# A change to a kernel

A Trainium2 kernel in Tile. Each change is traced through the code before it is run; then its result is given, and at the end why.

## The inputs

From the reference program:

~~~python
D_MODEL = 1024
BATCH = 1
SEQ = 512
DEPTH = 2
N_MIXERS = 2
N_SSD = (DEPTH + 1) // 2
N_GMLP = DEPTH // 2
SSD_EXPAND = 2
SSD_INNER = SSD_EXPAND * D_MODEL
SSD_HEADDIM = 64
SSD_HEADS = SSD_INNER // SSD_HEADDIM
SSD_GROUPS = 8
SSD_STATE = 128
SSD_CONV_DIM = SSD_INNER + 2 * SSD_GROUPS * SSD_STATE
SSD_IN_DIM = 2 * SSD_INNER + 2 * SSD_GROUPS * SSD_STATE + SSD_HEADS
CONV_K = 4
CHUNK = 128
DT_MIN = 0.001
DT_MAX = 0.1
GMLP_INNER = 2 * D_MODEL
GMLP_GROUPS = 16
GMLP_GROUP_DIM = GMLP_INNER // GMLP_GROUPS
GMLP_CHUNK = 128
FFN_DIM = int(math.ceil((8 * D_MODEL / 3) / 256) * 256)
PLE_DIM = 256
RMS_EPS = 1e-6
LN_EPS = 1e-5
kernel_name = 'hybrid_ssd_gmlp_trunk'
_first_inputs = setup_inputs
_narrow_inputs = setup_inputs
~~~

The reference program's inputs, by name, type and shape:

~~~text
x: float32 [1, 512, 1024]
p: float32 [2, 1, 512, 256]
norm_mix: float32 [2, 1024]
norm_ffn: float32 [2, 1024]
ssd_w_in: float32 [1, 1024, 6176]
ssd_conv_w: float32 [1, 4, 4096]
ssd_conv_b: float32 [1, 4096]
ssd_dt_bias: float32 [1, 32]
ssd_a_log: float32 [1, 32]
ssd_d: float32 [1, 32]
ssd_norm_w: float32 [1, 2048]
ssd_w_out: float32 [1, 2048, 1024]
gmlp_w_in: float32 [1, 1024, 4096]
gmlp_b_in: float32 [1, 4096]
gmlp_ln_w: float32 [1, 2048]
gmlp_ln_b: float32 [1, 2048]
gmlp_w_s: float32 [1, 16, 128, 128]
gmlp_b_s: float32 [1, 16, 128]
gmlp_w_out: float32 [1, 2048, 1024]
ffn_w_gate: float32 [2, 1024, 2816]
ffn_w_up: float32 [2, 1024, 2816]
ffn_w_down: float32 [2, 2816, 1024]
ple_w_proj: float32 [2, 256, 1024]
ple_norm: float32 [2, 1024]
ple_gate_norm: float32 [2, 1024]
ple_w_gate: float32 [2, 1024, 1024]
final_norm: float32 [1024]
~~~

## The kernel

This version passes the check below. Lines that stand in the diff are not repeated here, as marked.

~~~python
from contextlib import ExitStack
import concourse.bass as bass
import concourse.tile as tile
from concourse import mybir
from concourse.masks import make_identity
from concourse._compat import with_exitstack
F32 = mybir.dt.float32
F32R = mybir.dt.float32r
AF = mybir.ActivationFunctionType
ALU = mybir.AluOpType
P = 128
S = 512
DM = 1024
KD = DM // P
FF = 2816
NCH = 4
SI = 2048
RMS_EPS = 1e-6
LN_EPS = 1e-5
PRI = 400
def f32(ap):
    return ap.bitcast(F32)
class Weights:
    def __init__(self, tc, raw_pool, hl_pool, ahead=2):
        self.tc, self.nc, self.raw_pool, self.hl_pool, self.ahead = tc, tc.nc, raw_pool, hl_pool, ahead
        self.raws, self.units = [], []
        self.loaded = self.split = self.taken = 0
        self.tiles = {}
    def add(self, dmas, views):
        r = len(self.raws)
        self.raws.append([dmas, None])
        for v in views:
            self.units.append((r, v))
    def _load(self, r):
        while self.loaded <= min(r, len(self.raws) - 1):
            raw = self.raw_pool.tile([P, 2048], F32, tag="wraw", name=f"wraw{self.loaded}")
            for dst, src in self.raws[self.loaded][0]:
                self.nc.sync.dma_start(out=dst(raw), in_=src)
            self.raws[self.loaded][1] = raw
            self.loaded += 1
    def _split(self, i):
        nc = self.nc
        while self.split <= min(i, len(self.units) - 1):
            n = self.split
            r, view = self.units[n]
            self._load(r + 1)
            src = view(self.raws[r][1])
            a, b = src.shape[1], src.shape[2]
            hi = self.hl_pool.tile([P, 1024], F32R, tag="whi", name=f"whi{n}")
            lo = self.hl_pool.tile([P, 1024], F32R, tag="wlo", name=f"wlo{n}")
            hi = hi[:, : a * b].rearrange("p (a b) -> p a b", b=b)
            lo = lo[:, : a * b].rearrange("p (a b) -> p a b", b=b)
            nc.scalar.activation(hi, src, AF.Copy)
            nc.vector.tensor_tensor(lo, src, f32(hi), op=ALU.subtract)
            self.tiles[n] = (hi, lo)
            self.split += 1
    def get(self, n=1):
        i = self.taken
        with self.tc.high_priority(offset=PRI):
            self._split(i + max(n, self.ahead))
        self.taken += n
        return [self.tiles.pop(i + j) for j in range(n)]
@with_exitstack
def trunk(ctx: ExitStack, tc: tile.TileContext, x, p, norm_mix, norm_ffn, ssd_w_in, ssd_conv_w,
          ssd_conv_b, ssd_dt_bias, ssd_a_log, ssd_d, ssd_norm_w, ssd_w_out, gmlp_w_in, gmlp_b_in,
          gmlp_ln_w, gmlp_ln_b, gmlp_w_s, gmlp_b_s, gmlp_w_out, ffn_w_gate, ffn_w_up, ffn_w_down,
          ple_w_proj, ple_norm, ple_gate_norm, ple_w_gate, final_norm, out):
    nc = tc.nc
    act = nc.scalar.activation
    tt = nc.vector.tensor_tensor
    stt = nc.vector.scalar_tensor_tensor
    mm = nc.tensor.matmul
    cp = ctx.enter_context(tc.tile_pool(name="cp", bufs=1))
    hp = ctx.enter_context(tc.tile_pool(name="hp", bufs=1))
# ... lines 75 to 85 stand in the diff
        return hp.tile([P, S], dt, tag=tag, name=f"{tag}_{next(names)}")
    sets = ["x", "g"]
    def xslot(k):
# ... lines 89 to 98 stand in the diff
        W.add([(lambda t, kb=kb, cols=cols: t[:, : kb * cols].rearrange("p (k n) -> p k n", n=cols),
                v[:, :, col : col + cols])],
              [lambda t, kb=kb, cols=cols, m=m: t[:, : kb * cols].rearrange("p (k n) -> p k n", n=cols)
               [:, :, m * P : (m + 1) * P] for m in range(cols // P)])
    def add_proj(i):
        v = ple_w_proj[i].rearrange("(k p) n -> p k n", p=P)
        W.add([(lambda t: t.rearrange("p (k n) -> p k n", n=DM), v)],
              [lambda t, m=m: t.rearrange("p (k n) -> p k n", n=DM)[:, :, m * S : (m + 1) * S] for m in range(2)])
    def add_rows(src, row, kb):
        v = src[row * P : (row + kb) * P].rearrange("(k p) n -> p k n", p=P)
        W.add([(lambda t: t.rearrange("p (k n) -> p k n", n=DM), v)],
              [lambda t, m=m: t.rearrange("p (k n) -> p k n", n=DM)[:, :, m * S : (m + 1) * S] for m in range(2)])
    w_in0 = ssd_w_in[0]
    w_in0v = w_in0.rearrange("(k p) n -> p k n", p=P)
    def add_ffn(i):
        for part in FFN_PARTS:
            if i and part[0] == 8:
                add_proj(1)
            for j in range(part[0], part[1], 2):
                add_cols(ffn_w_gate[i], j * P, KD, 256)
                add_cols(ffn_w_up[i], j * P, KD, 256)
            kb = part[1] - part[0]
# ... lines 121 to 142 stand in the diff
    add_ffn(0)
    for m in range(4):
        add_cols(ple_w_gate[0], m * 256, KD, 256)
    for n in range(4):
        for h2 in range(2):
            v = gmlp_w_in[0][h2 * 512 : (h2 + 1) * 512, 2048 + n * 512 : 2048 + (n + 1) * 512]
            W.add([(lambda t: t.rearrange("p (k n) -> p k n", n=512), v.rearrange("(k p) n -> p k n", p=P))],
                  [lambda t, m=m: t.rearrange("p (k n) -> p k n", n=512)[:, 2 * m : 2 * m + 2] for m in range(2)])
    for half in range(2):
        for j in range(4):
            add_cols(gmlp_w_in[0], half * 1024 + j * 256, KD, 256)
        for m in range(4):
            add_cols(gmlp_w_out[0][half * 1024 : (half + 1) * 1024], m * 256, 8, 256)
    add_ffn(1)
    for m in range(4):
        add_cols(ple_w_gate[1], m * 256, KD, 256)
    ident = cp.tile([P, P], F32, name="ident")
    make_identity(nc, ident)
    ones = cp.tile([P, P], F32, name="ones")
    nc.vector.memset(ones, 1.0)
    U = cp.tile([P, P], F32, name="U")
    nc.gpsimd.memset(U, 1.0)
    nc.gpsimd.affine_select(out=U, in_=U, pattern=[[1, P]], compare_op=ALU.is_ge, fill=0.0, base=0, channel_multiplier=-1)
    Lm = work("yt")[:, :P]
    nc.gpsimd.memset(Lm, 1.0)
    nc.gpsimd.affine_select(out=Lm, in_=Lm, pattern=[[-1, P]], compare_op=ALU.is_gt, fill=0.0, base=0, channel_multiplier=1)
    Lr = cp.tile([P, P], F32R, name="Lr")
    nc.vector.tensor_copy(Lr, Lm)
    eps6 = cp.tile([P, 1], F32, name="eps6")
    nc.vector.memset(eps6, RMS_EPS)
    eps5 = cp.tile([P, 1], F32, name="eps5")
    nc.vector.memset(eps5, LN_EPS)
    rowN, rowA, rowB, rowC = work("rlo")[:, :P], work("Btok")[:, :P], work("cbm")[:, :P], work("prev")[:, :P]
    nc.scalar.dma_start(out=rowN[:16], in_=norm_mix.rearrange("i (b q) -> (i b) q", q=P))
    x_tok = []
    for c in range(NCH):
        a, b = slot(f"gh{2 * c}"), slot(f"gh{2 * c + 1}")
        nc.sync.dma_start(out=a, in_=x[0, c * P : (c + 1) * P, :S])
        nc.sync.dma_start(out=b, in_=x[0, c * P : (c + 1) * P, S:])
        x_tok.append((a, b))
    W._load(0)
    q = nc.gpsimd
    q.dma_start(out=rowA, in_=ssd_conv_w[0].rearrange("j (b q) -> (j b) q", q=P))
    nc.vector.memset(rowB[:32], 0.0)
    for dst, src in (((16, 32), norm_ffn.rearrange("i (b q) -> (i b) q", q=P)),
                     ((32, 64), ssd_conv_b[0].rearrange("(b q) -> b q", q=P)),
                     ((64, 80), ssd_norm_w[0].rearrange("(b q) -> b q", q=P)),
                     ((80, 96), ple_norm.rearrange("i (b q) -> (i b) q", q=P)),
                     ((112, 128), ple_gate_norm.rearrange("i (b q) -> (i b) q", q=P))):
        q.dma_start(out=rowB[dst[0] : dst[1]], in_=src)
    d2 = cp.tile([P, 2], F32, name="d2")
    q.dma_start(out=d2[96:112], in_=ssd_d[0].rearrange("(b h) -> b h", h=2))
    nc.gpsimd.tensor_copy(rowB[96:112].rearrange("b (h e) -> b h e", e=64),
                          d2[96:112].unsqueeze(2).to_broadcast([16, 2, 64]))
    dtb = cp.tile([P, 32], F32, name="dtb")
    alog = cp.tile([P, 32], F32, name="alog")
    q.dma_start(out=dtb, in_=ssd_dt_bias.partition_broadcast(P).rearrange("q o h -> q (o h)"))
    q.dma_start(out=alog, in_=ssd_a_log.partition_broadcast(P).rearrange("q o h -> q (o h)"))
    for dst, src in (((0, 8), final_norm.rearrange("(b q) -> b q", q=P)),
                     ((8, 24), gmlp_b_in[0, 0:2048].rearrange("(b q) -> b q", q=P)),
                     ((24, 40), gmlp_ln_w[0].rearrange("(b q) -> b q", q=P)),
                     ((40, 56), gmlp_ln_b[0].rearrange("(b q) -> b q", q=P))):
        q.dma_start(out=rowC[dst[0] : dst[1]], in_=src)
    p_tok = [None, None]
    def load_p(i):
        t = [work("u"), work("u")]
        for j in range(2):
            nc.scalar.dma_start(
                out=t[j].rearrange("q (c d) -> q c d", d=256),
                in_=p[i, 0, j * 256 : (j + 1) * 256].rearrange("(c q) d -> q c d", q=P))
        p_tok[i] = t
    def tr(ps, src):
        nc.tensor.transpose(ps, src, ident)
    pcols = cp.tile([P, 4, P], F32, name="pcols")
    def mm3(ps, wh, wl, xh, xl, start, stop):
        mm(ps, wl, xh, start=start, stop=False)
        mm(ps, wh, xl, start=False, stop=False)
        mm(ps, wh, xh, start=False, stop=stop)
    def split(src, hi, lo):
        act(hi, src, AF.Copy)
        tt(lo, src, f32(hi), op=ALU.subtract)
    def rstd_bcast(ps, eps):
        rs = work("rs")
        act(rs, ps, AF.Sqrt, bias=eps)
# ... lines 227 to 236 stand in the diff
            nc.vector.tensor_copy(t, ps)
            h_, l_ = work("lm", F32R), work("xdt", F32R)
            split(t, h_, l_)
            ph.append(h_)
            pl.append(l_)
        E, accum = [], None
        for m2 in range(2):
# ... lines 244 to 250 stand in the diff
                act(e, ps, AF.Identity, scale=pcol(80 + i * 8 + m))
                accum = sq_accum(ps, accum, m)
                E.append(e)
        rs = stat(accum, eps6)
        for m in range(8):
            nc.gpsimd.tensor_tensor(E[m], E[m], rs, op=ALU.mult)
        return E
    def sq_accum(src, accum, k, scale=1.0 / 32):
        sq = work("sq")
        act(sq, src, AF.Square, scale=scale)
        if accum is None:
            return sq
# ... lines 263 to 269 stand in the diff
        return pcols[:, 1, n : n + 1]
    def pcolC(n):
        return pcols[:, 2, n : n + 1]
# ... lines 273 to 279 stand in the diff
    Xh, Xl = [None] * KD, [None] * KD
    ss = cp.tile([P, NCH], F32, name="ss")
    ss2 = cp.tile([P, NCH, 2], F32, name="ss2")
    for c in range(NCH):
        for hf in range(2):
            dump = work("u")
            act(dump, x_tok[c][hf], AF.Square, scale=1.0 / 32, accum_out=ss2[:, c, hf : hf + 1])
    tt(ss, ss2[:, :, 0], ss2[:, :, 1], op=ALU.add)
    rtok = cp.tile([P, NCH], F32, name="rtok")
    act(rtok, ss, AF.Sqrt, bias=eps6)
    nc.vector.reciprocal(rtok, rtok)
# ... lines 291 to 303 stand in the diff
        act(H[k], ps, AF.Copy)
        t = work("acc")
        stt(t, H[k], pcolN(k), rs, op0=ALU.mult, op1=ALU.mult)
        Xh[k], Xl[k] = xslot(k)
        act(Xh[k], t, AF.Copy)
        (nc.gpsimd if k % 2 else nc.vector).tensor_tensor(Xl[k], t, f32(Xh[k]), op=ALU.subtract)
    to_columns(0, rowA, P)
    to_columns(1, rowB, P)
    to_columns(2, rowC, 56)
    class Norm:
        def __init__(self, col, tok=None, swap=False):
            self.col, self.tok, self.accum = col, tok, None
            if swap:
                nonlocal Xh, Xl
                Xh, Xl = [None] * KD, [None] * KD
                sets.reverse()
        def block(self, k):
            w = self.col(k)
            Xh[k], Xl[k] = xslot(k)
            act(Xh[k], H[k], AF.Identity, scale=w)
            stt(Xl[k], H[k], w, f32(Xh[k]), op0=ALU.mult, op1=ALU.subtract)
            self.accum = sq_accum(H[k], self.accum, k)
            if k == KD - 1:
                if self.tok is not None:
# ... lines 328 to 344 stand in the diff
            for ps in pss:
                evac(m, ps)
                m += 1
    def conv_silu(b, ps, dst):
        a = work("acc")
        act(a, ps, AF.Identity, scale=pcols[:, 0, 96 + b : 97 + b], bias=pcol(32 + b))
        for j in (2, 1, 0):
            d = 3 - j
            stt(a[:, d:], ps[:, : S - d], pcols[:, 0, j * 32 + b : j * 32 + b + 1], a[:, d:], op0=ALU.mult, op1=ALU.add)
        act(dst, a, AF.Silu)
    GH, GL = [None] * KD, [None] * KD
    grp = {}
    def in_proj(g):
        d = {"xs": [], "zs": []}
        grp[g] = d
        def bc(m, ps):
            t = work("CT" if m else "BT")
            conv_silu((24 if m else 16) + g, ps, t)
            d["C" if m else "B"] = t
        def xs(m, ps):
            t = work("xsT")
            conv_silu(2 * g + m, ps, t)
            d["xs"].append(t)
        def z(m, ps):
# ... lines 369 to 460 stand in the diff
            GH[k], GL[k] = gslot(k)
            stt(us[b], us[b], pcol(64 + 2 * g + b), rs, op0=ALU.mult, op1=ALU.mult)
# ... lines 463 to 472 stand in the diff
        return cp.tile([P, NCH, 32], F32, name=name)
    tmp = work("xdd").rearrange("q (n c h) -> q n c h", c=NCH, h=32)
    v, e_, s_, s2 = (tmp[:, n] for n in range(4))
    dt, da = ct("dt"), ct("da")
    tt(v, ps_dt[:, :P].rearrange("q (c h) -> q c h", h=32), dtb.unsqueeze(1).to_broadcast([P, NCH, 32]), op=ALU.add)
    act(s_, v, AF.Abs)
    act(e_, s_, AF.Exp, scale=-1.0)
    nc.vector.tensor_scalar_add(s_, e_, 2.0)
    nc.vector.reciprocal(s_, s_)
    tt(s_, s_, e_, op=ALU.mult)
    tt(s2, s_, s_, op=ALU.mult)
    nc.vector.tensor_scalar(dt, s2, 2.0 / 17, 2.0 / 15, op0=ALU.mult, op1=ALU.add)
    for n in (13, 11, 9, 7, 5, 3, 1):
        tt(dt, dt, s2, op=ALU.mult)
        nc.vector.tensor_scalar_add(dt, dt, 2.0 / n)
    tt(dt, dt, s_, op=ALU.mult)
    stt(dt, v, 0.0, dt, op0=ALU.max, op1=ALU.add)
    act(alog, alog, AF.Exp)
    stt(da, dt, -1.0, alog.unsqueeze(1).to_broadcast([P, NCH, 32]), op0=ALU.mult, op1=ALU.mult)
    dal = cp.tile([P, NCH, 32], F32, name="dal")
    dar = cp.tile([P, NCH, 32], F32R, name="dar")
# ... lines 494 to 521 stand in the diff
                after(m)
    nf = Norm(lambda k: pcol(16 + k))
    last_rows(nf.block)
    def ffn(norm, after, between=None):
        rs = norm.rs
        for pi, (b0, b1) in enumerate(FFN_PARTS):
            if pi == 1 and between is not None:
                between()
            for j in range(b0, b1, 2):
                gate = [None, None]
                def on_gate(m, ps):
                    a = work("acc")
                    tt(a, ps, rs, op=ALU.mult)
                    s = work("zs")
                    act(s, a, AF.Silu)
                    nc.gpsimd.tensor_tensor(s, s, rs, op=ALU.mult)
                    gate[m] = s
                def on_up(m, ps):
                    k = j - b0 + m
                    t = work("xsT")
                    tt(t, ps, gate[m], op=ALU.mult)
                    GH[k], GL[k] = gslot(k)
                    split(t, GH[k], GL[k])
                gemm(2, KD, Xh, Xl, on_gate, outer=2 if j == 0 else 0)
                gemm(2, KD, Xh, Xl, on_up)
            def on_down(m, ps, last=pi == 2):
                add_h(m, ps)
                if last:
                    after(m)
            gemm(8, b1 - b0, GH, GL, on_down, outer=2)
    def ple_gate(norm, xh, xl, E, after):
        rs = norm.rs
        def on(m, ps):
            a = work("acc")
            tt(a, ps, rs, op=ALU.mult)
            s = work("zs")
            act(s, a, AF.Sigmoid)
            nc.gpsimd.tensor_tensor(s, s, E[m], op=ALU.mult)
            tt(H[m], H[m], s, op=ALU.add)
            after(m)
        gemm(8, KD, xh, xl, on, outer=2)
    npg = Norm(lambda k: pcol(112 + k))
    ffn(nf, npg.block)
    xh, xl = Xh, Xl
# ... lines 566 to 588 stand in the diff
            stt(bsb[j][:, sl], ps[:, sl], pcolC(40 + 4 * j + gg), bsb[j][:, sl], op0=ALU.mult, op1=ALU.add)
    rs = nm1.rs
    V = [[None] * 4 for _ in range(NCH)]
# ... lines 592 to 598 stand in the diff
                k = 2 * kk + k2
                for c in range(NCH):
                    sl = slice(c * P, (c + 1) * P)
                    mm3(pss[c], Xh[k][:, sl], Xl[k][:, sl], wh[:, k2], wl[:, k2], k == 0, k == KD - 1)
        for c in range(NCH):
            t = work("acc")
            stt(t, pss[c], rtok1[:, c, 0:1], binb[n], op0=ALU.mult, op1=ALU.add)
            V[c][n] = slot(f"e{4 * n + c}") if n < 2 else work("zs" if n == 2 else "xsT")
            act(V[c][n], t, AF.Gelu)
            nc.vector.bn_stats(stats[:, c, n], V[c][n])
    for c in range(NCH):
        nc.vector.bn_aggr(mv[:, c], stats[:, c].rearrange("q a b -> q (a b)"))
    sd = cp.tile([P, NCH], F32, name="sd")
    act(sd, mv[:, :, 1], AF.Sqrt, bias=eps5)
    nc.vector.reciprocal(sd, sd)
    for n in range(4):
        for c in range(NCH):
            nc.vector.tensor_scalar(V[c][n], V[c][n], mv[:, c, 0:1], sd[:, c : c + 1], op0=ALU.subtract, op1=ALU.mult)
    nf1 = Norm(lambda k: pcol(24 + k))
    for half in range(2):
        def on_u(m, ps):
            g = half * 8 + m
            j, gg = g // 4, g % 4
            a = work("acc")
# ... lines 623 to 629 stand in the diff
            stt(mx.rearrange("d (c t) -> d c t", t=P), pm.rearrange("d (c t) -> d c t", t=P), pcolC(24 + g),
                bsb[j][:, gg * P : (gg + 1) * P].unsqueeze(1).to_broadcast([P, NCH, P]), op0=ALU.mult, op1=ALU.add)
            nc.gpsimd.tensor_tensor(mx, mx, uu, op=ALU.mult)
            GH[m], GL[m] = gslot(m)
            split(mx, GH[m], GL[m])
        gemm(8, KD, Xh, Xl, on_u)
        def on_out(m, ps):
            add_h(m, ps)
            if half:
                nf1.block(m)
        gemm(8, 8, GH, GL, on_out, outer=2)
    npg1 = Norm(lambda k: pcol(120 + k))
    load_p(1)
    ffn(nf1, npg1.block, lambda: E.__setitem__(slice(None), ple_embed(1)))
    fin = {"accum": None}
    HW = [None] * KD
    def last(m):
        fin["accum"] = sq_accum(H[m], fin["accum"], m)
        HW[m] = slot(f"xl{m}")
        act(HW[m], H[m], AF.Identity, scale=pcolC(m))
    ple_gate(npg1, Xh, Xl, E, last)
    rtok2 = cp.tile([P, NCH, 2], F32, name="rtok2")
# ... lines 652 to 658 stand in the diff
            if hf:
                act(o, ps, AF.Identity, scale=rtok2[:, c, 0:1])
            else:
                nc.vector.tensor_scalar_mul(o, ps, rtok2[:, c, 0:1])
            (nc.sync if hf else nc.scalar).dma_start(out=out[0, c * P : (c + 1) * P, hf * S : (hf + 1) * S], in_=o)
_INS = ['x', 'p', 'norm_mix', 'norm_ffn', 'ssd_w_in', 'ssd_conv_w', 'ssd_conv_b', 'ssd_dt_bias',
        'ssd_a_log', 'ssd_d', 'ssd_norm_w', 'ssd_w_out', 'gmlp_w_in', 'gmlp_b_in', 'gmlp_ln_w',
        'gmlp_ln_b', 'gmlp_w_s', 'gmlp_b_s', 'gmlp_w_out', 'ffn_w_gate', 'ffn_w_up', 'ffn_w_down',
        'ple_w_proj', 'ple_norm', 'ple_gate_norm', 'ple_w_gate', 'final_norm']
_OUTS = [((1, 512, 1024), 'float32')]
def kernel(**inputs):
    import numpy as _np
    import concourse.bacc as _bacc
    import concourse.tile as _tile
    from concourse import mybir as _mybir
    from concourse.bass_utils import run_bass_kernel_spmd as _run
    nc = _bacc.Bacc("TRN2", target_bir_lowering=False, num_devices=1)
    arrays, args = {}, []
    for name in _INS:
        a = _np.ascontiguousarray(inputs[name])
        arrays[f"in_{name}_dram"] = a
        args.append(nc.dram_tensor(f"in_{name}_dram", a.shape, _mybir.dt.from_np(a.dtype), kind="ExternalInput").ap())
    for i, (shape, dtype) in enumerate(_OUTS):
        dt = _mybir.dt.from_np(_np.dtype(dtype))
        args.append(nc.dram_tensor(f"out_{i}_dram", shape, dt, kind="ExternalOutput").ap())
    with _tile.TileContext(nc) as tc:
        trunk(tc, *args)
    r = _run(nc, [arrays], core_ids=[0])
    got = tuple(r.results[0][f"out_{i}_dram"] for i in range(len(_OUTS)))
    return got[0]
~~~

## The check

Each version is built for the chip and then run in the instruction-level simulator with its race detector on. The run must end, and the outputs must be finite and agree with the reference within bounds. A version can fail by a data race, a semaphore race, a deadlock, NaN or inf, wrong values, a read of memory that it has not written, or a refusal by the build. The simulator fills memory that was never written with NaN and refuses most reads of bytes that still belong to an earlier tile. Tile gives a tile its slot at its first write; tiles of one tag take their slots in the order in which the code first writes them, while other ready work may be reordered; a deadlock over slots is found when the kernel is built.

## Change 1, to the kernel above

~~~diff
--- before.py
+++ after.py
@@ -75,11 +75,10 @@
     raw_pool = ctx.enter_context(tc.tile_pool(name="wr", bufs=2))
     hl_pool = ctx.enter_context(tc.tile_pool(name="wh", bufs=3))
     wk = ctx.enter_context(tc.tile_pool(name="wk", bufs=1))
-    ps_mm = ctx.enter_context(tc.tile_pool(name="ps_mm", bufs=4, space=bass.MemoryType.PSUM))
-    ps_sm = ctx.enter_context(tc.tile_pool(name="ps_sm", bufs=4, space=bass.MemoryType.PSUM))
+    psp = ctx.enter_context(tc.tile_pool(name="psp", bufs=8, space=bass.MemoryType.PSUM))
     names = iter(range(10**6))
-    BUFS = {"zs": 4, "acc": 2, "xsT": 4, "BT": 1, "CT": 1, "Btok": 1, "xdt": 2, "xdd": 2,
-            "prev": 2, "rhi": 1, "rlo": 1, "lm": 2, "cbm": 1, "yt": 1, "u": 2, "sq": 2, "rs": 2}
+    BUFS = {"zs": 4, "acc": 2, "xsT": 4, "BT": 1, "CT": 2, "Btok": 1, "xdt": 2, "xdd": 1,
+            "prev": 1, "x3": 1, "rhi": 1, "rlo": 1, "lm": 2, "cbm": 1, "yt": 1, "u": 2, "sq": 2, "rs": 2}
     def work(tag, dt=F32):
         return wk.tile([P, S], dt, tag=tag, name=f"{tag}_{next(names)}", bufs=BUFS[tag])
     def slot(tag, dt=F32):
@@ -89,10 +88,8 @@
         return slot(f"{sets[0]}h{k}", F32R), slot(f"{sets[0]}l{k}", F32R)
     def gslot(k):
         return slot(f"{sets[1]}h{k}", F32R), slot(f"{sets[1]}l{k}", F32R)
-    def psmm():
-        return ps_mm.tile([P, S], F32, tag="mm", name=f"mm_{next(names)}")
-    def pssm():
-        return ps_sm.tile([P, S], F32, tag="sm", name=f"sm_{next(names)}")
+    def bank():
+        return psp.tile([P, S], F32, tag="ps", name=f"ps_{next(names)}")
     W = Weights(tc, raw_pool, hl_pool)
     def add_cols(src, col, kb, cols, units=None):
         v = src.rearrange("(k p) n -> p k n", p=P)
@@ -121,22 +118,24 @@
             for m in range(4):
                 add_cols(ffn_w_down[i][part[0] * P : part[1] * P], m * 256, kb, 256)
     FFN_PARTS = ((0, 8), (8, 16), (16, 22))
+    def add_dt():
+        v128 = lambda t: t[:, :1024].rearrange("p (k n) -> p k n", n=P)
+        W.add([(lambda t: v128(t)[:, :, :32], w_in0v[:, :, 6144:6176]),
+               (lambda t: v128(t)[:, :, 32:], w_in0v[:, :, 6048:6144])], [v128])
     def add_group(g):
         W.add([(lambda t: t.rearrange("p (k n) -> p k n", n=256)[:, :, :P], w_in0v[:, :, 4096 + g * P : 4096 + (g + 1) * P]),
                (lambda t: t.rearrange("p (k n) -> p k n", n=256)[:, :, P:], w_in0v[:, :, 5120 + g * P : 5120 + (g + 1) * P])],
               [lambda t, m=m: t.rearrange("p (k n) -> p k n", n=256)[:, :, m * P : (m + 1) * P] for m in range(2)])
+        if g == 0:
+            add_dt()
+        if g == 5:
+            for m in range(4):
+                add_cols(ssd_w_out[0][0:1024], m * 256, 8, 256)
         add_cols(w_in0, 2048 + g * 256, KD, 256)
         add_cols(w_in0, g * 256, KD, 256)
     for g in range(8):
         add_group(g)
-        if g == 0:
-            v128 = lambda t: t[:, :1024].rearrange("p (k n) -> p k n", n=P)
-            W.add([(lambda t: v128(t)[:, :, :32], w_in0v[:, :, 6144:6176]),
-                   (lambda t: v128(t)[:, :, 32:], w_in0v[:, :, 6048:6144])], [v128])
-            add_proj(0)
-        if g == 4:
-            for m in range(4):
-                add_cols(ssd_w_out[0][0:1024], m * 256, 8, 256)
+    add_proj(0)
     for m in range(4):
         add_cols(ssd_w_out[0][1024:1792], m * 256, 6, 256)
     add_rows(ssd_w_out[0], 14, 2)
@@ -227,10 +226,10 @@
         nc.vector.reciprocal(rs, rs)
         return rs
     def ple_embed(i):
-        load_ps = pssm()
+        load_ps = bank()
         ph, pl = [], []
         for kb in range(2):
-            ps = pssm() if kb else load_ps
+            ps = bank() if kb else load_ps
             for c in range(NCH):
                 tr(ps[:, c * P : (c + 1) * P], p_tok[i][c // 2][:, (c % 2) * 256 + kb * P : (c % 2) * 256 + (kb + 1) * P])
             t = work("acc")
@@ -244,7 +243,7 @@
             (wh, wl), = W.get()
             for mi in range(4):
                 m = m2 * 4 + mi
-                ps = psmm()
+                ps = bank()
                 for k in range(2):
                     mm3(ps, wh[:, k, mi * P : (mi + 1) * P], wl[:, k, mi * P : (mi + 1) * P], ph[k], pl[k], k == 0, k == 1)
                 e = slot(f"e{m}")
@@ -263,7 +262,7 @@
         nc.gpsimd.tensor_tensor(sq, sq, accum, op=ALU.add)
         return sq
     def stat(accum, eps):
-        ps = pssm()
+        ps = bank()
         mm(ps, ones, accum, start=True, stop=True)
         return rstd_bcast(ps, eps)
     def pcol(n):
@@ -273,7 +272,7 @@
     def pcolN(n):
         return pcols[:, 3, n : n + 1]
     def to_columns(j, rows, n):
-        ps = pssm()
+        ps = bank()
         nc.tensor.transpose(ps[:, :n], rows[:n], ident[:n, :n])
         nc.vector.tensor_copy(pcols[:, j, :n], ps[:, :n])
     H = [None] * KD
@@ -291,13 +290,13 @@
     diag = work("xdd")
     for c in range(NCH):
         nc.vector.tensor_scalar_mul(diag[:, c * P : (c + 1) * P], ident, rtok[:, c : c + 1])
-    ps = pssm()
+    ps = bank()
     mm(ps, ones, diag, start=True, stop=True)
     rs = work("rs")
     act(rs, ps, AF.Copy)
     to_columns(3, rowN, 16)
     for k in range(KD):
-        ps = pssm()
+        ps = bank()
         for c in range(NCH):
             tr(ps[:, c * P : (c + 1) * P], x_tok[c][k // 4][:, (k % 4) * P : (k % 4 + 1) * P])
         H[k] = slot(f"h{k}")
@@ -328,17 +327,19 @@
                     rstd_tok(self.accum, self.tok)
                 self.rs = stat(self.accum, eps6)
     def rstd_tok(accum, dst):
-        ps = pssm()
+        ps = bank()
         for c in range(NCH):
             mm(ps[:, 2 * c : 2 * c + 2], accum[:, c * P : (c + 1) * P], ones[:, :2], start=True, stop=True)
         act(dst.rearrange("q c o -> q (c o)"), ps[:, : 2 * NCH], AF.Sqrt, bias=eps6)
         nc.vector.reciprocal(dst, dst)
-    def gemm(n, KB, hi, lo, evac, outer=0):
+    def gemm(n, KB, hi, lo, evac, outer=0, before=None):
         m = 0
         while m < n:
             cnt = outer if m == 0 and outer > 1 else 1
             us = W.get(cnt)
-            pss = [psmm() for _ in range(cnt)]
+            if before is not None:
+                before()
+            pss = [bank() for _ in range(cnt)]
             for k in range(KB):
                 for (wh, wl), ps in zip(us, pss):
                     mm3(ps, wh[:, k], wl[:, k], hi[k], lo[k], k == 0, k == KB - 1)
@@ -369,92 +370,110 @@
             t = work("zs")
             act(t, ps, AF.Silu)
             d["zs"].append(t)
-        gemm(2, KD, Xh, Xl, bc, outer=2 if g == 0 else 0)
-        gemm(2, KD, Xh, Xl, xs)
-        gemm(2, KD, Xh, Xl, z)
+        return bc, xs, z
     def hb(t, g, c0, c1):
         return t[:, c0:c1, 4 * g : 4 * g + 4].unsqueeze(3).to_broadcast([P, c1 - c0, 4, 64])
+    def v3(t):
+        return t.rearrange("q (h e) -> q h e", e=64)
+    def v4(t):
+        return t.rearrange("q (c h e) -> q c h e", h=4, e=64)
+    def hc(t, g, c, n=64):
+        return t[:, c, 4 * g : 4 * g + 4].unsqueeze(2).to_broadcast([P, 4, n])
     def ssd(g):
         d = grp.pop(g)
         BT, CT, xsT, zs = d["B"], d["C"], d["xs"], d["zs"]
-        ps = pssm()
-        for c in range(NCH):
-            sl = slice(c * P, (c + 1) * P)
-            mm(ps[:, sl], BT[:, sl], CT[:, sl], start=True, stop=True)
-        cbm = work("cbm")
-        tt(cbm.rearrange("q (c l) -> q c l", l=P), ps.rearrange("q (c l) -> q c l", l=P),
-           U.unsqueeze(1).to_broadcast([P, NCH, P]), op=ALU.mult)
-        ps = pssm()
-        for c in range(NCH):
-            sl = slice(c * P, (c + 1) * P)
-            tr(ps[:, sl], BT[:, sl])
-        Btok = work("Btok")
-        act(Btok, ps, AF.Copy)
-        xdt, xdd = [], []
-        for c2 in range(2):
-            ps = pssm()
-            for cc in range(2):
-                c = 2 * c2 + cc
-                for b in range(2):
-                    tr(ps[:, cc * 256 + b * P : cc * 256 + (b + 1) * P], xsT[b][:, c * P : (c + 1) * P])
-            t = work("xdt")
-            tt(t.rearrange("q (c h e) -> q c h e", h=4, e=64), ps.rearrange("q (c h e) -> q c h e", h=4, e=64),
-               hb(dt, g, 2 * c2, 2 * c2 + 2), op=ALU.mult)
-            xdt.append(t)
-        for c2 in range(2):
-            n = 2 - c2
-            t = work("xdd")
-            nc.gpsimd.tensor_tensor(t[:, : n * 256].rearrange("q (c h e) -> q c h e", h=4, e=64),
-                                    xdt[c2][:, : n * 256].rearrange("q (c h e) -> q c h e", h=4, e=64),
-                                    hb(dec, g, 2 * c2, 2 * c2 + n), op=ALU.mult)
-            xdd.append(t)
-        pst = [pssm(), pssm()]
-        for c in range(3):
-            o = (c % 2) * 256
-            mm(pst[c // 2][:, o : o + 256], Btok[:, c * P : (c + 1) * P], xdd[c // 2][:, o : o + 256], start=True, stop=True)
-        pv = [work("prev"), work("prev")]
-        prev = [pv[0][:, :256], pv[0][:, 256:], pv[1][:, :256]]
-        nc.vector.tensor_copy(prev[0], pst[0][:, :256])
-        for c in (1, 2):
-            v3 = lambda t: t.rearrange("q (h e) -> q h e", e=64)
-            nc.gpsimd.tensor_tensor(v3(prev[c]), v3(prev[c - 1]),
-                                    cd[:, c, 4 * g : 4 * g + 4].unsqueeze(2).to_broadcast([P, 4, 64]), op=ALU.mult)
-            tt(prev[c], prev[c], pst[c // 2][:, (c % 2) * 256 : (c % 2 + 1) * 256], op=ALU.add)
-        psy = None
-        psT = [pssm(), pssm()]
-        for c in range(NCH):
+        sl = [slice(c * P, (c + 1) * P) for c in range(NCH)]
+        segs = {}
+        def seg(c):
             rh, rl = work("rhi", F32R), work("rlo", F32R)
-            for r, src in ((rh, dah), (rl, dal)):
+            for r, src in ((rl, dal), (rh, dah)):
                 nc.gpsimd.tensor_tensor(r.rearrange("q (h l) -> q h l", l=P), U.unsqueeze(1).to_broadcast([P, 4, P]),
-                                        src[:, c, 4 * g : 4 * g + 4].unsqueeze(2).to_broadcast([P, 4, P]), op=ALU.mult)
-            ps = pssm()
+                                        hc(src, g, c, P), op=ALU.mult)
+            ps = bank()
             mm(ps, Lr, rl, start=True, stop=False)
             mm(ps, Lr, rh, start=False, stop=True)
             lm = work("lm")
             act(lm, ps, AF.Exp)
-            nc.vector.tensor_tensor(lm.rearrange("q (h l) -> q h l", l=P), lm.rearrange("q (h l) -> q h l", l=P),
-                                    cbm[:, c * P : (c + 1) * P].unsqueeze(1).to_broadcast([P, 4, P]), op=ALU.mult)
-            psy = pssm()
+            l3 = lm.rearrange("q (h l) -> q h l", l=P)
+            tt(l3, l3, cbm[:, sl[c]].unsqueeze(1).to_broadcast([P, 4, P]), op=ALU.mult)
+            segs[c] = lm
+        def y(c, yt):
+            lm = segs.pop(c)
+            psy = bank()
             for hh in range(4):
                 mm(psy[:, hh * 64 : (hh + 1) * 64], lm[:, hh * P : (hh + 1) * P],
                    xdt[c // 2][:, (c % 2) * 256 + hh * 64 : (c % 2) * 256 + (hh + 1) * 64], start=True, stop=True)
-            yt = work("yt")
             if c == 0:
-                nc.vector.tensor_copy(yt[:, :256], psy[:, :256])
+                nc.vector.tensor_copy(yt, psy[:, :256])
             else:
-                mm(psy[:, 256:], CT[:, c * P : (c + 1) * P], prev[c - 1], start=True, stop=True)
-                v3 = lambda t: t.rearrange("q (h e) -> q h e", e=64)
-                tt(v3(yt[:, :256]), v3(psy[:, 256:]), ecs[:, c, 4 * g : 4 * g + 4].unsqueeze(2).to_broadcast([P, 4, 64]), op=ALU.mult)
-                tt(yt[:, :256], yt[:, :256], psy[:, :256], op=ALU.add)
+                mm(psy[:, 256:], CT[:, sl[c]], prev[c - 1], start=True, stop=True)
+                tt(v3(yt), v3(psy[:, 256:]), hc(ecs, g, c), op=ALU.mult)
+                tt(yt, yt, psy[:, :256], op=ALU.add)
+        us = []
+        def tail(c2, yt):
+            ps = bank()
+            for cc in range(2):
+                for b in range(2):
+                    tr(ps[:, b * 256 + cc * P : b * 256 + (cc + 1) * P], yt[:, cc * 256 + b * P : cc * 256 + (b + 1) * P])
             for b in range(2):
-                tr(psT[b][:, c * P : (c + 1) * P], yt[:, b * P : (b + 1) * P])
-        us, accum = [], None
-        for b in range(2):
-            u = work("u")
-            stt(u, xsT[b], pcol(96 + 2 * g + b), psT[b], op0=ALU.mult, op1=ALU.add)
-            tt(u, u, zs[b], op=ALU.mult)
-            accum = sq_accum(u, accum, b, scale=1.0 / 16)
-            us.append(u)
+                if c2 == 0:
+                    us.append(work("u"))
+                o = us[b][:, c2 * 256 : (c2 + 1) * 256]
+                stt(o, xsT[b][:, c2 * 256 : (c2 + 1) * 256], pcol(96 + 2 * g + b), ps[:, b * 256 : (b + 1) * 256],
+                    op0=ALU.mult, op1=ALU.add)
+                tt(o, o, zs[b][:, c2 * 256 : (c2 + 1) * 256], op=ALU.mult)
+        ps = bank()
+        for c in range(NCH):
+            mm(ps[:, sl[c]], BT[:, sl[c]], CT[:, sl[c]], start=True, stop=True)
+        cbm = work("cbm")
+        tt(cbm.rearrange("q (c l) -> q c l", l=P), ps.rearrange("q (c l) -> q c l", l=P),
+           U.unsqueeze(1).to_broadcast([P, NCH, P]), op=ALU.mult)
+        ps = bank()
+        for c in range(NCH):
+            tr(ps[:, sl[c]], BT[:, sl[c]])
+        Btok = work("Btok")
+        act(Btok, ps, AF.Copy)
+        xdt = []
+        for c2 in range(2):
+            ps = bank()
+            for cc in range(2):
+                for b in range(2):
+                    tr(ps[:, cc * 256 + b * P : cc * 256 + (b + 1) * P], xsT[b][:, sl[2 * c2 + cc]])
+            t = work("xdt")
+            tt(v4(t), v4(ps), hb(dt, g, 2 * c2, 2 * c2 + 2), op=ALU.mult)
+            xdt.append(t)
+        x01, p01, x3 = work("xdd"), work("prev"), work("x3")
+        nc.gpsimd.tensor_tensor(v4(x01), v4(xdt[0]), hb(dec, g, 0, 2), op=ALU.mult)
+        nc.gpsimd.tensor_tensor(v3(x3[:, :256]), v3(xdt[1][:, :256]), hc(dec, g, 2), op=ALU.mult)
+        xdd = [x01[:, :256], x01[:, 256:], x3[:, :256]]
+        prev = [p01[:, :256], p01[:, 256:], x3[:, 256:]]
+        yield
+        seg(0)
+        seg(1)
+        yield
+        pst = [bank(), bank()]
+        for c in range(3):
+            mm(pst[c // 2][:, (c % 2) * 256 : (c % 2 + 1) * 256], Btok[:, sl[c]], xdd[c], start=True, stop=True)
+        nc.vector.tensor_copy(prev[0], pst[0][:, :256])
+        for c in (1, 2):
+            nc.gpsimd.tensor_tensor(v3(prev[c]), v3(prev[c - 1]), hc(cd, g, c), op=ALU.mult)
+            tt(prev[c], prev[c], pst[c // 2][:, (c % 2) * 256 : (c % 2 + 1) * 256], op=ALU.add)
+        yt = work("yt")
+        y(0, yt[:, :256])
+        seg(2)
+        yield
+        y(1, yt[:, 256:])
+        seg(3)
+        yield
+        tail(0, yt)
+        yt = work("yt")
+        y(2, yt[:, :256])
+        yield
+        y(3, yt[:, 256:])
+        yield
+        tail(1, yt)
+        accum = sq_accum(us[1], sq_accum(us[0], None, 0, scale=1.0 / 16), 1, scale=1.0 / 16)
+        yield
         rs = stat(accum, eps5)
         for b in range(2):
             k = 2 * (g % 4) + b
@@ -463,10 +482,11 @@
             split(us[b], GH[k], GL[k])
     def add_h(m, ps):
         tt(H[m], H[m], ps, op=ALU.add)
-    in_proj(0)
+    bc, xs, z = in_proj(0)
+    gemm(2, KD, Xh, Xl, bc, outer=2)
     dtT = work("lm")
     gemm(1, KD, Xh, Xl, lambda m, ps: nc.vector.tensor_copy(dtT[:32], ps[:32]))
-    ps_dt = pssm()
+    ps_dt = bank()
     for c in range(NCH):
         nc.tensor.transpose(ps_dt[:, c * 32 : (c + 1) * 32], dtT[:32, c * P : (c + 1) * P], ident[:32, :32])
     def ct(name):
@@ -494,28 +514,42 @@
     act(dar, da, AF.Copy)
     dah = f32(dar)
     tt(dal, da, dah, op=ALU.subtract)
+    gemm(2, KD, Xh, Xl, xs)
     ecs, dec, cd = ct("ecs"), ct("dec"), ct("cd")
-    ps = pssm()
+    ps = bank()
     daf = da.rearrange("q c h -> q (c h)")
     for j, mat in enumerate((U, f32(Lr), ones)):
         mm(ps[:, j * P : (j + 1) * P], mat, daf, start=True, stop=True)
     for j, dst in enumerate((ecs, dec, cd)):
         act(dst.rearrange("q c h -> q (c h)"), ps[:, j * P : (j + 1) * P], AF.Exp)
+    running = []
+    def step():
+        for gen in list(running):
+            try:
+                next(gen)
+            except StopIteration:
+                running.remove(gen)
+    for g in range(8):
+        if g:
+            bc, xs, z = in_proj(g)
+            gemm(2, KD, Xh, Xl, bc, before=step)
+            if g == 5:
+                gemm(8, 8, GH, GL, add_h)
+            gemm(2, KD, Xh, Xl, xs, before=step)
+        gemm(1, KD, Xh, Xl, z, before=step)
+        running.append(ssd(g))
+        gemm(1, KD, Xh, Xl, lambda m, ps: z(1, ps), before=step)
     load_p(0)
+    step()
     E = ple_embed(0)
-    for g in range(8):
-        if g == 4:
-            gemm(8, 8, GH, GL, add_h)
-        ssd(g)
-        if g < 7:
-            in_proj(g + 1)
-    gemm(8, 6, GH, GL, add_h)
+    gemm(8, 6, GH, GL, add_h, before=step)
+    assert not running
     def last_rows(after):
         for m2 in range(2):
             (wh, wl), = W.get()
             for mi in range(4):
                 m = m2 * 4 + mi
-                ps = psmm()
+                ps = bank()
                 for k in range(2):
                     mm3(ps, wh[:, k, mi * P : (mi + 1) * P], wl[:, k, mi * P : (mi + 1) * P], GH[6 + k], GL[6 + k], k == 0, k == 1)
                 add_h(m, ps)
@@ -566,23 +600,23 @@
     rtok1 = cp.tile([P, NCH, 2], F32, name="rtok1")
     nm1 = Norm(lambda k: pcolN(8 + k), tok=rtok1, swap=True)
     ple_gate(npg, xh, xl, E, nm1.block)
-    bsb = [work("prev"), work("prev"), work("lm"), work("lm")]
+    bsb = [work("prev"), work("CT"), work("lm"), work("lm")]
     for j in range(4):
         nc.scalar.dma_start(out=bsb[j].rearrange("q (g t) -> q g t", t=P),
                             in_=gmlp_b_s[0, 4 * j : 4 * j + 4].partition_broadcast(P))
-    binb = [work("xdt"), work("xdt"), work("xdd"), work("xdd")]
+    binb = [work("xdt"), work("xdt"), work("xdd"), work("x3")]
     for j in range(4):
         nc.scalar.dma_start(out=binb[j], in_=gmlp_b_in[0, 2048 + j * S : 2048 + (j + 1) * S].partition_broadcast(P))
     wsT = [work("rhi"), work("rlo"), work("cbm"), work("Btok")]
     for j in range(4):
         w = work("zs")
         nc.scalar.dma_start(out=w.rearrange("t (g s) -> t g s", s=P), in_=gmlp_w_s[0, 4 * j : 4 * j + 4].rearrange("g t s -> t g s"))
-        ps = pssm()
+        ps = bank()
         for gg in range(4):
             tr(ps[:, gg * P : (gg + 1) * P], w[:, gg * P : (gg + 1) * P])
         tt(wsT[j].rearrange("s (g t) -> s g t", t=P), ps.rearrange("s (g t) -> s g t", t=P),
            U.unsqueeze(1).to_broadcast([P, 4, P]), op=ALU.mult)
-        ps = pssm()
+        ps = bank()
         mm(ps, ones, wsT[j], start=True, stop=True)
         for gg in range(4):
             sl = slice(gg * P, (gg + 1) * P)
@@ -592,7 +626,7 @@
     stats = cp.tile([P, NCH, 4, 6], F32, name="stats")
     mv = cp.tile([P, NCH, 2], F32, name="mv")
     for n in range(4):
-        pss = [psmm() for _ in range(NCH)]
+        pss = [bank() for _ in range(NCH)]
         for kk in range(4):
             (wh, wl), = W.get()
             for k2 in range(2):
@@ -623,7 +657,7 @@
             tt(a, ps, rs, op=ALU.mult)
             uu = work("u")
             act(uu, a, AF.Gelu, bias=pcolC(8 + g))
-            pm = pssm()
+            pm = bank()
             for c in range(NCH):
                 mm(pm[:, c * P : (c + 1) * P], V[c][j][:, gg * P : (gg + 1) * P], wsT[j][:, gg * P : (gg + 1) * P], start=True, stop=True)
             mx = work("BT" if m % 2 else "CT")
@@ -652,7 +686,7 @@
     rstd_tok(fin["accum"], rtok2)
     for c in range(NCH):
         for hf in range(2):
-            ps = pssm() if hf else psmm()
+            ps = bank() if hf else bank()
             for kk in range(4):
                 tr(ps[:, kk * P : (kk + 1) * P], HW[4 * hf + kk][:, c * P : (c + 1) * P])
             o = slot(f"xh{2 * c + hf}")
~~~

### Trace

1. The diff, in order.
- Pools: `ps_mm` (4) and `ps_sm` (4) become `psp`, 8 PSUM slots under one tag `ps`. `BUFS`: CT 1→2, xdd 2→1, prev 2→1, new x3 with 1.
- `psmm`/`pssm` become `bank`.
- Weight list: `add_dt` moves inside `add_group(0)`, the first output block moves inside `add_group(5)`, and `add_proj(0)` moves behind all groups.
- `ple_embed`, `stat`, `to_columns`, `diag`, `rstd_tok` and the x transposes: only the PSUM name changes.
- `gemm` gains `before`, called after `W.get` and before the banks are named.
- `in_proj` returns its evacuators. `ssd` becomes a generator with seven yields and different tiles for xdd, prev, yt and u.
- The group 0 start is split. `running`/`step` drive the generators; `load_p(0)`, a `step()` and `ple_embed(0)` follow the loop.
- gMLP staging: bsb takes prev, CT, lm, lm; binb takes xdt, xdt, xdd, x3. The other edits are PSUM names.

2. Space. CT +1, xdd −1, prev −1, x3 +1: the net is zero tiles of 2 KiB per partition. PSUM is 8 × 2 KiB = 16 KiB, the full size the Trainium skill's PSUM page gives. No growth.

3. Do weight units still match the gets? Group 0: 2 bc units, 1 dt, 2 xs, 2 z. The code takes `outer=2`, then 1, then 2, then 1+1. Group 5: 2 bc, then 4 raws × 2 = 8 units, and `gemm(8, 8, GH, GL, add_h)` stands between bc and xs. After group 7: 2 proj units for the two gets in `ple_embed`, then 8 units with kb=6, then the rows. They match.

4. Generator stages, cut at the yields. A: cbm, Btok, two xdt, x01, x3. B: `seg(0)`, `seg(1)`. C: states, `y(0)`, `seg(2)`. D: `y(1)`, `seg(3)`. E: `tail(0)`, `y(2)`. F: `y(3)`. G: `tail(1)` and the squares. H: `stat`, then GH/GL.
   Group 0: stage A runs in the `before` of its second z gemm. `zs` is the same list object as `d["zs"]`, so `zs[1]`, appended afterwards, exists by `tail(0)` in E.

5. Trips for g ≥ 1, with p = g−1: bc0 runs H(p−1), B(p); bc1 runs C(p); xs0 D(p); xs1 E(p); z0 F(p); z1 G(p), A(g). For g=5, H(3) runs in bc0, so GH[6], GH[7] exist before the 8-block gemm. H(4), which overwrites slots 0 and 1, runs in trip 6. The order closes.

6. Slots within the loop.
- BT (1): BT(p) is last read in A(p), before BT(g) is written at bc0.
- CT (2): CT(p) is read until `y(3)` in F(p), while CT(g) is written at bc1. Two slots suffice.
- xsT and zs (4 each): two of p and two of g; those of p−1 ended in G(p−1).
- xdt, cbm, Btok, xdd, prev, x3: last reads are no later than F(p), ahead of A(g). The third state lives in `x3[:, 256:]`, written in C and read in F.
- lm (2): `y(0)` precedes `seg(2)` and `y(1)` precedes `seg(3)`.
- u (2): us(p) starts in E(p), and us(p−1) ended in H(p−1) at bc0 of the same trip.
- rlo and rhi have one slot each; rl is written first in each segment, and the tags are separate.
The steady state has no slot cycle.

7. Bytes read before written? `p01` gets `prev[0]` by the copy from `pst[0]`, then `prev[1]`, before `y(1)` and `y(2)`. Each yt half is written by `y` before `tail` transposes it. `tail` fills all 512 columns of its bank (b × cc × 128). Columns 256: of `pst[1]` are neither written nor read. Nothing unwritten is read.

8. The end of the loop. Trip 7's last step runs G(6) and A(7), so `running` = [6, 7]. Then `load_p(0)` names two u tiles while us(6) still holds both u slots until H(6). Is that a deadlock? H(6) needs only rs, a bank and GH/GL slots, nothing from the p tiles. The scheduler may place H(6) ahead of the waiting DMAs. This one alone resolves.

9. The explicit `step()` runs H(6) and B(7). B(7) writes lm(7,0) and lm(7,1), filling both lm slots. Their readers are `y(0)` in C(7) and `y(1)` in D(7). Both xdt slots hold xdt(7,0) and xdt(7,1), written in A(7); `y(0)`, `y(1)` read the first and `y(2)`, `y(3)` the second. C(7) and later run only in `gemm(8, 6, GH, GL, add_h, before=step)`, after `E = ple_embed(0)`.

10. `ple_embed(0)` does `h_, l_ = work("lm", F32R), work("xdt", F32R)` for kb=0 and kb=1: two lm and two xdt tiles. All four are operands of `mm3(..., ph[k], pl[k], k == 0, k == 1)` for all eight m, so they are released only after those products. Can reordering rescue this, as in step 8?
- The second l_ needs a second xdt slot; if it is that of xdt(7,1), its release requires `y(2)` and `y(3)`.
- `y(2)` reads lm(7,2), which `seg(2)` writes in C(7). In the lm tag this tile comes after both h_ tiles, since first writes keep code order.
- Even if `y(0)` and `y(1)` are pulled forward and free both lm slots, the two h_ tiles take them. lm(7,2) then waits for an h_ release.
- An h_ release needs the E products, which need both l_ tiles.
The likely circle is: second l_ → xdt(7,1) release → `y(2)` → lm(7,2) → h_ release → E products → second l_. Every edge is a data read or a slot with a fixed count of 2.

11. There is a second, shorter circle through PSUM. Every bank has tag `ps`, so `y(0)`'s psy is first written after ple_embed's E banks. The E banks need h_ in lm, and the first h_ needs lm(7,0) or lm(7,1) released. Those releases need psy of `y(0)` or `y(1)`, which come behind the E banks. So even the pull-forward allowed in step 10 is barred. The old code ran `ple_embed(0)` before `ssd(0)`, when no lm or xdt tile of a group was live.

12. Remaining places. `gemm(8, 6, ...)` calls `before` eight times; six finish C..H of group 7, so `assert not running` holds while tracing. It reads GH[0..5], set by H(4) to H(6); `last_rows` reads GH[6], GH[7] from H(7). In the gMLP staging, bsb[1] holds one CT slot and mx uses the other for odd... the code reads `"BT" if m % 2 else "CT"`, so even m rotates through the remaining CT slot. binb on xdd and x3 has one live tile in each. The later `ple_embed(1)` has no generator around it; whether binb's xdt tiles are done by then follows from their last read in the V loop, earlier in code. These close.

13. Weighing. No operand rule, race or unwritten read precedes the scheduling stage. Tracing should finish in Python, and slot assignment should then find no runnable instruction once `ple_embed(0)`'s splits wait on lm and xdt while group 7 stands after stage B. The circle of step 11 holds on every schedule, so the forecast is a deadlock found by the build.

Verdict before the run: it deadlocks (chance of passing: 3 in 100).

### Result

The version deadlocked.

~~~text
DeadlockException: Deadlock detected!
Tile xdd_924_6727 (needed by I-6731, InstDMACopy from kernel.py::609) is waiting for a slot of tag 'xdd' of pool 'wk' (bufs=1); all of that tag's slots are held by xdd_538_3396.
Tile wraw32_3607 (needed by I-3608, InstDMACopy from kernel.py::38) is waiting for a slot of tag 'wraw' of pool 'wr' (bufs=2); all of that tag's slots are held by wraw30_3309, wraw31_3489.
Tile x3_925_6728 (needed by I-6732, InstDMACopy from kernel.py::609) is waiting for a slot of tag 'x3' of pool 'wk' (bufs=1); all of that tag's slots are held by x3_540_3398.
Tile whi60_3542 (needed by I-3544, InstActivation from kernel.py::53) is waiting for a slot of tag 'whi' of pool 'wh' (bufs=3); all of that tag's slots are held by whi57_3311, whi58_3350, whi59_3491.
Tile rlo_604_3673 (needed by I-3674, InstTensorTensor from kernel.py::390) is waiting for a slot of tag 'rlo' of pool 'wk' (bufs=1); all of that tag's slots are held by rlo_598_3631.
Tile rhi_603_3672 (needed by I-3675, InstTensorTensor from kernel.py::390) is waiting for a slot of tag 'rhi' of pool 'wk' (bufs=1); all of that tag's slots are held by rhi_597_3630.
Tile lm_561_3474 (needed by I-3476, InstActivation from kernel.py::221) is waiting for a slot of tag 'lm' of pool 'wk' (bufs=2); all of that tag's slots are held by lm_554_3454, lm_558_3464.
If the tiles on a line above must be live at the same time, raise bufs= for their tag or give some of them another tag.
  line 718, in kernel: with _tile.TileContext(nc) as tc:
~~~

## Trying a fix

Step 11 found it. lm_561_3474 is the first h_ of ple_embed(0); lm_554_3454 and lm_558_3464 are group 7's seg(0) and seg(1). The embedding and its weights must follow group 7; moving both keeps the overlap, and load_p(0) must follow us(7).

~~~diff
--- before.py
+++ after.py
@@ -136,7 +136,7 @@
     for g in range(8):
         add_group(g)
-    add_proj(0)
     for m in range(4):
         add_cols(ssd_w_out[0][1024:1792], m * 256, 6, 256)
+    add_proj(0)
     add_rows(ssd_w_out[0], 14, 2)
     add_ffn(0)
@@ -540,9 +540,9 @@
         running.append(ssd(g))
         gemm(1, KD, Xh, Xl, lambda m, ps: z(1, ps), before=step)
-    load_p(0)
     step()
-    E = ple_embed(0)
     gemm(8, 6, GH, GL, add_h, before=step)
     assert not running
+    load_p(0)
+    E = ple_embed(0)
     def last_rows(after):
         for m2 in range(2):
~~~

The six remaining stages of group 7 run inside the eight calls of the output gemm, so its lm, xdt and u tiles have all their readers in front of the embedding. The unit order becomes eight output units, two projection units, two row units, as the gets take them. No slot is added. The remaining risk is a race or slot circle in the later phases that the build had not yet reached; the printed lifetimes show none. Chance of passing: 88 in 100.

The patched version passed the check.

The pass confirms that tracing, slot assignment and the values hold once `ple_embed(0)` follows the last stage of group 7; it was not run on a chip. The patch cures the fault for the check and gives up the embedding's overlap with those stages. "must follow group 7" is too strong: taking h_ and l_ from tiles outside lm and xdt, free at the call, is another place to mend. No run tested either hunk alone.

## Why change 1 failed

The rule, from the check's text, is that tiles of one tag are first written in code order, so a bank needed to release a tile must not stand behind banks that wait for that tile. Before the change, `ple_embed(0)` stood ahead of `ssd(0)`, and its output banks came from `ps_mm`, apart from those of `ssd`. `ple_embed(1)` may keep lm and xdt, since no generator is suspended there and the last reads of `bsb` and `binb` stand earlier in code.

On a chip. The build stops while the instructions are being ordered, so no program exists and nothing reaches a chip.

The trace in hindsight. Step 11 decided it. The message settles that already the first h_ waits, and no u tile appears among the waiters, so the doubt in step 8 closed correctly.

Step 10 is false in "An h_ release needs the E products, which need both l_ tiles": the first h_ is read only by its own l_ subtraction and by the products with k == 0, which need the first l_ alone. That circle does not close, so "Every edge is a data read or a slot with a fixed count of 2" is also false: the second l_ can take the xdt slot of the first l_ and need not wait for xdt(7,1). The k == 0 products of all eight E banks, which the eight slots of `ps` can hold, release the first l_ as well as the first h_; only the order of the banks in step 11 closes a circle. No second fault showed, and the patched version does not have the circle of step 11.

To carry over. When a generator is suspended at a yield and other code is inserted before it resumes, list the slots it holds. Where the inserted code takes a tile of a full tag, check that the reads which release a slot do not themselves need that code to finish; `load_p(0)` took the full tag u and did no harm, because H(6) needed nothing from it. Check also that, in a shared PSUM tag, the banks releasing those slots do not come after banks that wait for them.
